# A change to a kernel

A Trainium2 kernel in raw Bass. Each change is traced through the code before it is run; then its result is given, and at the end why.

## The inputs

From the reference program:

~~~python
D_MODEL = 1024
BATCH = 1
SEQ = 1024
DEPTH = 1
HEAD_DIM = 64
N_HEADS_DIL = 8
N_HEADS_SB = 8
DIL_WIDTH = N_HEADS_DIL * HEAD_DIM
SB_WIDTH = N_HEADS_SB * HEAD_DIM
DIL_PATTERNS = ((128, 1), (512, 4), (2048, 16))
BLOCK = 128
ROPE_THETA = 500000.0
ROPE_DIM = HEAD_DIM // 4
N_MEM = 256
N_HEADS_MEM = 4
MEM_HEAD_DIM = 128
MEM_WIDTH = N_HEADS_MEM * MEM_HEAD_DIM
D_FF = -(-(8 * D_MODEL) // (3 * 256)) * 256
IN_COLS = 3 * DIL_WIDTH + 3 * SB_WIDTH + 2 * D_MODEL
RMS_EPS = 1e-6
MAX_POS_OFFSET = 1024
kernel_name = "hybrid_dilated_stickbreak_gated_block"
_drawn_inputs = setup_inputs
def setup_inputs(seed: int = 0) -> dict:
    key = jax.random.key(seed)
    ks = jax.random.split(key, 20)
    def w(k, shape):
        return jax.random.normal(k, shape, jnp.float32) * (shape[-2] ** -0.5)
    def gain(k, shape):
        return 1.0 + 0.01 * jax.random.normal(k, shape, jnp.float32)
    x = jax.random.normal(ks[0], (BATCH, SEQ, D_MODEL), jnp.float32)
    mem = jax.random.normal(ks[1], (BATCH, N_MEM, D_MODEL), jnp.float32)
    offs = jax.random.randint(ks[2], (BATCH, 1), 0, MAX_POS_OFFSET, dtype=jnp.int32)
    positions = offs + jnp.arange(SEQ, dtype=jnp.int32)[None, :]
    return {
        "x": x,
        "mem": mem,
        "positions": positions,
        "g_mix": gain(ks[3], (DEPTH, D_MODEL)),
        "w_in": w(ks[4], (DEPTH, D_MODEL, IN_COLS)),
        "w_up_a": w(ks[5], (DEPTH, DIL_WIDTH, D_MODEL)),
        "w_up_b": w(ks[6], (DEPTH, SB_WIDTH, D_MODEL)),
        "w_out": w(ks[7], (DEPTH, D_MODEL, D_MODEL)),
        "g_mem_q": gain(ks[8], (DEPTH, D_MODEL)),
        "g_mem_kv": gain(ks[9], (DEPTH, D_MODEL)),
        "w_q_mem": w(ks[10], (DEPTH, D_MODEL, MEM_WIDTH)),
        "w_kv_mem": w(ks[11], (DEPTH, D_MODEL, 2 * MEM_WIDTH)),
        "w_o_mem": w(ks[12], (DEPTH, MEM_WIDTH, D_MODEL)),
        "g_ffn": gain(ks[13], (DEPTH, D_MODEL)),
        "w_ffn_gate": w(ks[14], (DEPTH, D_MODEL, D_FF)),
        "w_ffn_up": w(ks[15], (DEPTH, D_MODEL, D_FF)),
        "w_ffn_down": w(ks[16], (DEPTH, D_FF, D_MODEL)),
        "g_final": gain(ks[17], (D_MODEL,)),
    }
def setup_inputs(seed=0):
    import zlib
    import numpy as np
    out = dict(_drawn_inputs(seed))
    spreads = {}
    factors = {'g_mix': 8.0, 'g_mem_q': 8.0, 'g_mem_kv': 8.0, 'g_ffn': 7.79, 'g_final': 5.751}
    for name, (base, spread) in spreads.items():
        noise = np.random.default_rng([zlib.crc32(name.encode()), seed]).standard_normal(out[name].shape)
        drawn = base * np.exp(spread * noise) if base else spread * noise
        out[name] = __import__('jax').numpy.asarray(drawn.astype(out[name].dtype))
    for name, factor in factors.items():
        out[name] = (out[name] * factor).astype(out[name].dtype)
    return out
~~~

## The kernel

This version passes the check below. Parts that the changes do not touch are left out, as marked.

~~~python
from contextlib import ExitStack
import concourse.bass as bass
from concourse import mybir
ALU = mybir.AluOpType
ACT = mybir.ActivationFunctionType
F32 = mybir.dt.float32
F32R = mybir.dt.float32r
I32 = mybir.dt.int32
AX_X = mybir.AxisListType.X
P = 128
T = 1024
D = 1024
KT = D // P
HALF = 512
NB = T // P
HD = 64
PAIRS = 4
NM = 256
# ... lines 19 to 26 left out
CHUNK = 3
CHUNKS_DOWN = 3
DOWN_GROUPS = CHUNKS_DOWN * KT // 2
CW = CHUNK * P
SEVEN_PAIRS = CHUNK * CHUNKS_DOWN
N_TILES = PAIRS * TILES_IN + KT + KT + MH + 2 * MH + KT // 2 + 4 * FPAIRS + 2 * DOWN_GROUPS + 4
# ... lines 33 to 38 stand in the diff
MADE = {"T3": 1, "T1": 2, "T2": 3, "T4": 4}
GROUPS = 2 * FPAIRS
SNAP_BANK = (6, 7, 4, 5)
PLACES = 34
LOADS = 12
# ... lines 44 to 67 left out
CHUNKS = chunks_of("A", range(NB)) + chunks_of("B", reversed(range(NB)))
# ... lines 69 to 75 left out
def opens(s):
    _, b, c, n = CHUNKS[s]
# ... lines 78 to 104 left out
        self.after = {"dve": [[] for _ in range(SLOTS + 2)], "act": [[] for _ in range(SLOTS + 2)]}
# ... lines 106 to 138 left out
HEAD = ("K0", "QA", "KA", "VA", "K1", "K2", "K3", "V0", "V1", "V2", "V3")
HEAD_BANK = {"QA": 0, "KA": 2, "VA": 4}
KV_BANK = (6, 7, 6, 7, 2, 3, 6, 7)
def blk(n, size=P):
    return slice(n * size, (n + 1) * size)
def build(nc, xT, memT, positions, gains, weights, ident_d, rope_d, bias_d, mask_d, outT):
    with ExitStack() as ctx:
# ... lines 146 to 149 left out
        def sem(name):
            return ctx.enter_context(nc.semaphore(name))
# ... lines 152 to 167 left out
        def phase(*tensors):
            with ExitStack() as p:
                return [p.enter_context(nc.sbuf_tensor(n, s, d)) for n, s, d in tensors]
        (sq0, pos_i, ang, rnd, mg_hi, mg_lo, x_f, mem_f, mem_sq, _, mem_r, k_f) = phase(
            ("sq0", [P, 2, T], F32), ("pos_i", [P, T], I32), ("ang", [P, T], F32), ("rnd", [P, 2, T], F32),
            ("mg_hi", [P, KT, NM], F32R), ("mg_lo", [P, KT, NM], F32R), ("x_f", [P, KT, T], F32),
            ("mem_f", [P, KT, NM], F32), ("mem_sq", [P, KT, NM], F32), ("pad_h", [P, 45 * P], F32),
            ("mem_r", [P, NM], F32), ("k_f", [P, NM], F32))
        (_, vm_out, _, km_out) = phase(
            ("pad_x", [P, 12 * T], F32), ("vm_out", [P, 2, 2, MH * P], F32R),
            ("pad_k", [P, 6 * T], F32), ("km_out", [P, 2, MH, NM], F32R))
        (sin_t, cos_t, qkA_q_hi, qkA_q_lo, qkA_k_hi, qkA_k_lo, qkB_q_hi, qkB_q_lo, qkB_k_hi,
         qkB_k_lo, vA, vB, pt, rows, e_row, mask_r, ident_r, _, raw, swap, bias_A, mask_B,
         zero_r, o_low, o_sum) = phase(
            ("sin_m", [P, T], F32), ("cos_m", [P, T], F32),
            *[(f"qk{n}", [P, T], F32R) for n in range(8)],
# ... lines 184 to 186 left out
            ("raw", [P, 3, T], F32), ("swap", [P, T], F32),
            ("bias_A", [P, T], F32), ("mask_B", [P, P], F32), ("zero_r", [P, P], F32R),
# ... lines 189 to 191 left out
        (oa_first,) = phase(("oa_first", [P, 2, T], F32R))
        vA_flat = vA[:].rearrange("p b h a d -> p (b h a d)")
        o_a = [(oa_first[:, 0, :], oa_first[:, 1, :]), (qkA_q_hi[:], qkA_q_lo[:]), (qkA_k_hi[:], qkA_k_lo[:]),
               (vA_flat[:, blk(0, T)], vA_flat[:, blk(1, T)])]
# ... lines 196 to 199 left out
        (m_hi, m_lo, _, g_a, g_b, y_a, y_b) = phase(
            ("m_hi", [P, KT, T], F32R), ("m_lo", [P, KT, T], F32R), ("pad_g", [P, EARLY_H * T + HALF], F32),
            ("g_a", [P, 2, T], F32), ("g_b", [P, 2, T], F32),
            ("y_a", [P, 4, HALF], F32), ("y_b", [P, 2, HALF], F32))
        (_, h, sq, q_t) = phase(
            ("pad_m", [P, 2 * KT * T + HALF], F32), ("h", [P, KT, T], F32), ("sq", [P, T], F32), ("q_t", [P, T], F32))
        (qm_hi, qm_lo, km, vm, p_m, pm_hi, pm_lo) = phase(
            ("qm_hi", [P, MH, T], F32R), ("qm_lo", [P, MH, T], F32R),
            ("km", [P, 2, MH, NM], F32R), ("vm", [P, 2, 2, MH * P], F32R),
            ("p_m", [P, 3, 2, NM], F32), ("pm_hi", [P, 2, 2, 2 * P], F32R), ("pm_lo", [P, 2, 2, 2 * P], F32R))
        (left_b, g_f, u_f, snap, left_2, t_raw) = phase(
            ("left_b", [P, 2, 2, HALF], F32R), ("g_f", [P, 2, T], F32), ("u_f", [P, 2, T], F32),
            ("snap", [P, 4, HALF], F32), ("left_2", [P, 7, 2, HALF], F32R), ("t_raw", [P, 3, HALF], F32))
# ... lines 213 to 218 stand in the diff
                return n_hi[:, r, blk(k, HALF)], n_lo[:, r, blk(k, HALF)]
            if k == 2:
                return left_2[:, r, 0, :], left_2[:, r, 1, :]
            if name in ("A11", "A22"):
                at = blk(name == "A22", HALF)
                return n_hi[:, KT - 1, at], n_lo[:, KT - 1, at]
            t, r = (left_a, int(name[1]) - 1) if name in ("S1", "S2", "S3") else (left_b, int(name == "S4"))
            return t[:, r, 0, :], t[:, r, 1, :]
        def cell(i):
            at = i % PLACES
            if at < 28:
                return left(tuple(LEFT)[at // 4], at % 4)
# ... lines 231 to 239 left out
        def ring(pos):
            return SLOT[pos] // 2, SLOT[pos] % 2 * HALF
# ... lines 242 to 252 left out
        nhi_ready, nlo_ready = sem("nhi_ready"), sem("nlo_ready")
# ... lines 254 to 271 left out
        msq, mmean, mrms_raw, mrms, mg_hi_s, mg_lo_s = (
            sem("msq"), sem("mmean"), sem("mrms_raw"), sem("mrms"), sem("mg_hi_s"), sem("mg_lo_s"))
        r_col_full, r_col_ready, k_f_ready = sem("r_col_full"), sem("r_col_ready"), sem("k_f_ready")
        kv_full, kv_hi_s, kv_lo_s = sem("kv_full"), sem("kv_hi_s"), sem("kv_lo_s")
        ms_full, mx_ready, mp_exp, mr_ready, mp_ready = (
# ... lines 277 to 283 stand in the diff
        a_out, a_in = sem("a_out"), [sem(f"a{o}_in") for o in range(LOADS)]
        hid_sum, h_grown = sem("hid_sum"), sem("h_grown")
        a_hi_s, a_lo_s = sem("a_hi_s"), sem("a_lo_s")
        out_ready, out_ready_p, out_done = sem("out_ready"), sem("out_ready_p"), sem("out_done")
        tail_squared, tail_summed, d_rounded = sem("tail_squared"), sem("tail_summed"), sem("d_rounded")
# ... lines 289 to 293 left out
        B_GATED = B_ROUND + (PAIRS - 1) * BANKS_ROUND + 2 * len(LAST.names)
# ... lines 295 to 316 left out
        DVE_NORMS = ((0, 1, 2, 6, 7), (0, 1, 2, 6, 7))
# ... lines 318 to 329 left out
        def _(sp):
# ... lines 331 to 341 left out
            with sp.Fori(1, W_FF // 2) as i:
                for b in range(2):
                    sp.wait_ge(w_split, i * 2 + (b - 1))
                    src = weights[bass.ds(i * 2 + b, 1), :, :].rearrange("o p n -> p (o n)")
                    sp.dma_start(stage[:, b, :], src).then_inc(w_in_s[b], 16)
# ... lines 347 to 440 left out
            made = 0
            for half, ks in POOL_NORMS:
                for k in ks:
                    made += 1
                    sp.wait_ge(out_ready_p, made)
                    sp.dma_start(outT[k][:, blk(half, HALF)], h[:, k, blk(half, HALF)]).then_inc(out_done, 16)
        @block.gpsimd
        def _(pool):
            def split(b, loaded, tile_free, number):
# ... lines 450 to 458 left out
                for part in range(4):
                    at = blk(part, 2 * P)
                    ins = pool.tensor_tensor(w_lo[:, b, at], stage[:, b, at], w_hi[:, b, at].bitcast(F32), ALU.subtract)
                ins.then_inc(w_split, 1)
            for t in range(len(HEAD)):
                pool.wait_ge(w_rounded, t + 1)
                for part in range(4):
                    at = blk(part, 2 * P)
                    ins = pool.tensor_tensor(w_lo[:, t % 2, at], stage[:, t % 2, at], w_hi[:, t % 2, at].bitcast(F32), ALU.subtract)
# ... lines 468 to 471 left out
                for b in range(2):
                    split(b, i * 16 + 16, i * 2 + b, i * 2 + (b + 1))
            def add_square(q):
                part = rms[:, blk(q % 4 in (1, 2), HALF)]
# ... lines 476 to 489 stand in the diff
                    pool.wait_ge(w_rounded, g * 7 + (W_FF + pos + 1))
                    for part in range(2):
                        at = slice(c + part * 2 * P, c + (part + 1) * 2 * P)
                        ins = pool.tensor_tensor(w_lo[:, b, at], right(name)[:, blk(part, 2 * P)],
                                                 w_hi[:, b, at].bitcast(F32), ALU.subtract)
                    ins.then_inc(w_split, 1)
            def first_split(nth, number):
                for part in range(4):
# ... lines 498 to 502 left out
                    ins = pool.tensor_tensor(w_lo[:, 0, at], stage[:, 0, at], w_hi[:, 0, at].bitcast(F32), ALU.subtract)
# ... lines 504 to 506 left out
            for e in range(7 * DOWN_GROUPS):
                b, c = e % 4 // 2, e % 2 * HALF
                pool.wait_ge(w_rounded, W_RING + e + 1)
                for part in range(2):
                    at = slice(c + part * CW // 2, c + (part + 1) * CW // 2)
                    ins = pool.tensor_tensor(w_lo[:, b, at], right(RIGHT[e % 7])[:, blk(part, CW // 2)],
                                             w_hi[:, b, at].bitcast(F32), ALU.subtract)
# ... lines 514 to 532 left out
        def _(pe):
            def passes(bank, units, mv_hi, mv_lo, which, ks, first, last, wait=None):
                n = 0
                total = len(which) * len(ks)
                for p in which:
                    w = w_lo if p == 2 else w_hi
                    mv = mv_lo if p == 1 else mv_hi
                    for k in ks:
                        if wait and p != 2 and k in (ks[0], ks[-1]):
                            made, count = wait[p]
                            pe.wait_ge(made, count + (k == ks[-1]))
# ... lines 544 to 552 left out
            def product(bank, b, half, which=(0, 1, 2), hi=None, lo=None, wait=None):
                hi, lo = hi or n_hi, lo or n_lo
# ... lines 555 to 591 left out
            def round_(i, plan):
                base = i * N_CHUNKS
                bank = i * BANKS_ROUND + B_ROUND
                def logits(s):
                    m, qb, c, _ = CHUNKS[s]
# ... lines 597 to 624 left out
                def attend(s):
                    m, _, c, n = CHUNKS[s]
# ... lines 627 to 673 left out
            def memory_tile(name):
                index, n = HEAD.index(name), int(name[1])
                pe.wait_ge(w_rounded, index + 1)
                b = index % 2
                if name[0] == "K":
# ... lines 679 to 682 left out
                    for p in range(3):
                        if p == 2:
                            begin_tile(index + 1)
                        first, last = passes(ps[:, KV_BANK[n], 0:NM], lambda k: (b, k * P), lambda k: mg_hi[:, k, :],
                                             lambda k: mg_lo[:, k, :], (p,), range(KT), p == 0, p == 2)
                        if p == 0:
                            first.then_inc(w_begun, 1)
# ... lines 690 to 709 left out
            def head_half(name, half, which=(0, 1, 2)):
                index = HEAD.index(name)
                if name == "VA":
                    pe.wait_ge(xmean_raw, half + 1)
                if which[0] == 0 and half == 0:
                    pe.wait_ge(w_rounded, index + 1)
# ... lines 716 to 722 left out
            def first_tile(name):
                b = HEAD.index(name) % 2
                pe.wait_ge(w_rounded, HEAD.index(name) + 1)
                for n, p in enumerate((0, 2, 1)):
# ... lines 727 to 729 left out
                    for half in range(2):
                        for k in range(KT):
                            if half == 0 and p != 2:
                                pe.wait_ge(nlo_ready if p else nhi_ready, k + 1)
# ... lines 734 to 775 left out
            for n in range(LIFT, KT):
                for half in range(2):
                    c = 2 * (n - LIFT) + half
                    _, last = up_a(n, half, (0, 1, 2), {0: B_GATED - 1, 1: B_GATED}.get(c, B_GATED + c - 3 if c > 3 else None))
# ... lines 780 to 832 left out
            for s in range(MU + 3):
# ... lines 834 to 870 left out
                if s in OM_PARTS:
# ... lines 872 to 878 left out
                    lead, _ = om_unit(0, c, heads, heads[0] == 0, False)
# ... lines 880 to 892 left out
            def seven(g, up, first=False):
                y, z, x = (3, 4, 5) if up else (0, 1, 2)
                for pos, (bank, opening, closing) in enumerate((
                        (y, True, False), (z, True, False), (y, False, False), (z, False, True),
                        (y, False, False), (x, True, True), (y, False, True))):
                    name = ("A11", "S1", "S2", "S4", "S3", "A12", "A22")[pos]
                    b, c = ring(pos)
                    pe.wait_ge(w_split, g * 7 + (W_FF + pos + 1))
                    if pos == 0 and not first:
                        pe.wait_ge(c_read, g * 3 - 3)
                    if pos in (2, 3, 4, 6):
                        pe.wait_ge(snapped, g * 4 + {2: 1, 3: 2, 4: 3, 6: 4}[pos])
# ... lines 905 to 918 stand in the diff
            with pe.Fori(1, FPAIRS) as i:
                seven(i * 2, False)
                seven(i * 2 + 1, True)
            def halves(first, half):
                return lambda k: cell(first + 2 * k + half)[0], lambda k: cell(first + 2 * k + half)[1]
# ... lines 924 to 938 left out
            def seven_down(d):
                g, y, z, x = GROUPS + d, d % 2, 2, 3
                for pos, (bank, opening, closing) in enumerate((
                        (y, True, False), (z, True, False), (y, False, False), (z, False, True),
                        (y, False, False), (x, True, True), (y, False, True))):
                    e = 7 * d + pos
                    b, c = e % 4 // 2, e % 2 * HALF
                    first = 4 + 21 * (d // (KT // 2)) + CHUNK * pos
                    pe.wait_ge(w_split, W_RING + e + 1)
                    if pos == 0 and d < 2:
                        pe.wait_ge(bank_free, B_FF + 14)
                    elif pos == 0:
                        pe.wait_ge(h_grown, 7 * (d - 1))
                    if pos == 1 and d == 0:
                        pe.wait_ge(bank_free, B_FF + 16)
                    elif pos in (1, 5) and d:
                        pe.wait_ge(h_grown, 7 * (d - 1) + {1: 4, 5: 6}[pos])
                    if pos in (2, 3, 4, 6):
                        pe.wait_ge(snapped, g * 4 + {2: 1, 3: 2, 4: 3, 6: 4}[pos])
                    for p, w in enumerate((w_hi, w_hi, w_lo)):
                        if d % (KT // 2) == 0 and p < 2:
                            pe.wait_ge((a_hi_s, a_lo_s)[p], first + CHUNK)
# ... lines 961 to 982 left out
            for n, c in enumerate((0, 2, 3, 1)):
                pe.wait_ge(h_grown, 7 * (DOWN_GROUPS - 1) + {0: 0, 2: 4, 3: 6, 1: 7}[c])
                lead, _ = last_down(c, (0,), False)
# ... lines 986 to 988 left out
            for c in range(2 * KT):
                if c < 4:
                    _, last = last_down(c, (1,), True)
# ... lines 992 to 1003 left out
        def _(act):
# ... lines 1005 to 1013 left out
            def factors(number):
# ... lines 1015 to 1019 left out
                act.activation(rms[:], rms[:], ACT.Exp, scale=-0.5).then_inc(rms_ready, 1)
            def kv_hi(t):
                if t < MH:
                    act.wait_ge(k_f_ready, t + 1)
                    act.activation(km_out[:, 0, t, :], k_f[:], ACT.Copy).then_inc(kv_hi_s, 1)
                else:
# ... lines 1026 to 1028 left out
                    act.activation(vm_out[:, 0, mt, blk(pair, NM)], ps[:, KV_BANK[t], 0:NM], ACT.Copy,
                                   scale=r_col[:, mt:mt + 1]).then_inc(kv_hi_s, 1)
# ... lines 1031 to 1036 left out
            def round_w(t):
# ... lines 1038 to 1041 left out
                act.activation(w_hi[:, b, :], stage[:, b, :], ACT.Copy).then_inc(w_rounded, 1)
            def square(k):
                if k >= 2:
                    act.wait_ge(summed, k)
                act.activation(sq0[:, k % 2, :], x_f[:, k, :], ACT.Square).then_inc(squared, 1)
            round_w(0)
            for k in range(KT):
                act.wait_ge(tile_in[k], 16)
                act.activation(n_hi[:, k, :], x_f[:, k, :], ACT.Copy, scale=gain[:, G_MIX + k:G_MIX + k + 1]
                               ).then_inc(nhi_ready, 1)
                if k == 3:
                    round_w(1)
            for k in range(KT):
# ... lines 1055 to 1057 left out
                if k == 5:
                    act.wait_ge(mrms_raw, 1)
                    step(act.activation(mem_r[:], mem_r[:], ACT.Ln))
                    act.activation(mem_r[:], mem_r[:], ACT.Exp, scale=-0.5).then_inc(mrms, 1)
# ... lines 1062 to 1066 left out
            def round_hi(name):
                m, which = name[1], name[0]
                act.activation(qk[m][0 if which == "Q" else 2][:], raw[:, RAW[name], :], ACT.Copy).then_inc(qk_hi_s, 1)
            def v_hi(m, half, number, b):
                act.wait_ge(vt_full, number)
                act.activation(v_of[m][:, blk(half, 4), :, 0, :],
                               ps[:, b, :].rearrange("p (n h d) -> p n h d", n=4, h=2), ACT.Copy).then_inc(vt_hi_s, 1)
# ... lines 1074 to 1109 left out
            def round_(i, plan):
# ... lines 1111 to 1129 left out
                def scaled(s):
                    act.wait_ge(logits_full, base + (s + 1))
                    act.activation(row_of(s), ps[:, 2:4, 0:width(s)], ACT.Copy, scale=HD ** -0.5).then_inc(logits_free, 1)
                def softplus_rest(s):
# ... lines 1134 to 1138 left out
                    act.activation(e, e, ACT.Exp, scale=-1.0).then_inc(act_step, 1)
# ... lines 1140 to 1149 left out
                for s in range(SLOTS + 2):
# ... lines 1151 to 1155 left out
                    if 0 <= u < N_CHUNKS:
                        n = CHUNKS[u][3]
                        act.wait_ge(pt_full, base + (u + 1))
                        act.activation(pt[:, :, 0:n, 0, :], ps_t[:, :, 0:n, :], ACT.Copy).then_inc(pt_hi_s, 1)
                    u = s - LAG - 1
                    if closes(u):
                        act.wait_ge(av_full, i * QUERIES + (query(u) + 1))
                        act.activation(o_low[:, query(u) % 2, :, :], ps_o[HD:P, query(u) % 2, :, 0, :], ACT.Copy).then_inc(o_low_s, 1)
# ... lines 1164 to 1212 left out
            def round_o_a(k):
                act.wait_ge(oa_in[k], 16)
                act.activation(o_a[k][0], o_a[k][1].bitcast(F32), ACT.Copy).then_inc(oa_hi_s, 1)
# ... lines 1216 to 1220 left out
            def round_o_b(k):
                act.wait_ge(ob_in[k - KT // 2], 16)
                act.activation(n_hi[:, k, :], n_lo[:, k, :].bitcast(F32), ACT.Copy).then_inc(ob_hi_s, 1)
            def store_o(i, s):
                m, qb, _, _ = CHUNKS[s]
# ... lines 1226 to 1232 left out
            act.activation(mask_r[:], mask_B[:], ACT.Copy).then_inc(mask_ready, 1)
            act.activation(ident_r[:], ident[:], ACT.Copy).then_inc(mask_ready, 1)
            act.activation(zero_r[:], ident[:], ACT.Copy, scale=0.0).then_inc(mask_ready, 1)
# ... lines 1236 to 1271 left out
            for j in range(KT):
# ... lines 1273 to 1279 left out
                for half in range(2):
                    act.wait_ge(y_ready, 2 * j + half + 1)
                    act.activation(m_hi[:, j, blk(half, HALF)], y_a[:, (2 * j + half) % 4, :], ACT.Copy).then_inc(m_hi_s, 1)
# ... lines 1283 to 1289 left out
            def next_operand(j, number, g, banks):
# ... lines 1291 to 1295 left out
                act.activation(nj, hj, ACT.Copy, scale=gj).then_inc(nhi_ready, 1)
# ... lines 1297 to 1307 left out
            def q_round(t):
                act.wait_ge(bank_free, B_QM + 2 * t + 2)
                act.activation(qm_hi[:, t, :], q_t[:], ACT.Copy).then_inc(qm_hi_s, 1)
            q_round(0)
            for s in range(MU + 4):
                if s < MU:
                    act.wait_ge(mx_ready, s + 1)
                    for j in range(2):
                        c = 2 * (s % 2) + j
                        ins = act.activation(p_m[:, s % 3, j, :], ps[:, 2 + s % 2, blk(j, NM)], ACT.Exp,
                                             scale=P ** -0.5, bias=stat[:, 1, c:c + 1], accum_out=stat[:, 2, c:c + 1])
# ... lines 1319 to 1327 left out
                if 0 <= u < MU:
                    hd, qp = divmod(u, HU)
                    act.wait_ge(mav_full, u + 1)
                    act.activation(qm_hi[:, hd, blk(qp, 2 * P)], ps[:, 6 + u % 2, 0:2 * P], ACT.Copy).then_inc(om_hi, 1)
                if s % HU == 2 and s // HU + 1 < MH:
                    q_round(s // HU + 1)
            def right_hi(g, pos, first=False):
                name = RIGHT[pos]
                if first and pos < 4:
                    act.wait_ge(w_begun, W_FF + pos // 2)
                elif pos < 3:
                    act.wait_ge(w_begun, g * 7 + (W_FF - 7 + pos + 4 + 2))
                elif pos == 3:
                    act.wait_ge(w_begun, g * 7 + (W_FF - 7 + 3 + 2))
                else:
                    act.wait_ge(w_begun, g * 7 + (W_FF + pos - 4 + 2))
                if name[0] == "T":
# ... lines 1345 to 1347 left out
                b, c = ring(pos)
                act.activation(w_hi[:, b, c:c + HALF], right(name), ACT.Copy).then_inc(w_rounded, 1)
            def residual(n, c):
                j, half = n + 4 * (c // 2), c in (1, 2)
                return h[:, j, blk(half, HALF)], gain[:, G_FFN + j:G_FFN + j + 1]
            def square(n, c):
                q = 4 * n + c
                act.wait_ge(summed, 2 * KT + 1 + max(0, q - 1))
                act.activation(sq[:, blk(q % 2, HALF)], residual(n, c)[0], ACT.Square).then_inc(squared, 1)
            def left_hi(n, name, c=None):
                hi, _ = left(name, n)
                if c is None:
                    act.wait_ge(sum_s, 4 * n + {"S1": 2, "S2": 2, "S3": 3, "S4": 4}[name])
                    act.activation(hi, unrounded(name, n), ACT.Copy).then_inc(nhi_ready, 1)
                else:
                    act.wait_ge(bank_free, B_OM + 4 * n + c + 1)
                    src, g = residual(n, c)
                    act.activation(hi, src, ACT.Copy, scale=g).then_inc(nhi_ready, 1)
            def om_weights(b):
                act.wait_ge(w_in_s[b], W_FF // 2 * 16)
                act.wait_ge(w_begun, W_FF - 2 + b)
                act.activation(w_hi[:, b, :], stage[:, b, :], ACT.Copy).then_inc(w_rounded, 1)
            for n in range(4):
                if n == 2:
                    om_weights(1)
                left_hi(n, "A11", 0)
# ... lines 1374 to 1384 stand in the diff
                if n == 3:
                    right_hi(0, 1, True)
# ... lines 1387 to 1400 stand in the diff
                    act.wait_ge(c_read, g * 3 - 1)
                bank = 3 * up + (which == 1)
                act.activation(snap[:, which, :], ps[:, bank, :], ACT.Copy).then_inc(snapped, 1)
            def silu(g, f):
# ... lines 1405 to 1407 left out
                    act.wait_ge(c_read, g * 3 + 3)
                act.activation(g_f[:, f, :], g_f[:, f, :], ACT.Silu).then_inc(silu_ready, 1)
            def group(g, up, first=False, ending=False):
                begun = first and not up
# ... lines 1412 to 1430 stand in the diff
                right_hi(g + 1, 0)
                if begun:
                    factors(3)
                    act.preload_act_table(ACT.Silu)
                right_hi(g + 1, 1)
                if not up:
# ... lines 1437 to 1439 left out
                if not up:
                    silu(g, 0)
            def cells_hi(cells):
                for i in cells:
                    o = operand_of(i)
                    act.wait_ge(a_in[o % LOADS], loaded(o))
                    act.activation(cell(i)[0], cell(i)[1].bitcast(F32), ACT.Copy).then_inc(a_hi_s, 1)
            def plain_hi(loaded, number, cells):
                act.wait_ge(w_in_s[0], loaded)
                act.wait_ge(w_begun, number - 1)
                act.activation(w_hi[:, 0, 0:HALF], stage[:, 0, 0:HALF], ACT.Copy).then_inc(d_rounded, 1)
                cells_hi(cells)
                act.wait_ge(w_begun, number)
                act.activation(w_hi[:, 0, HALF:], stage[:, 0, HALF:], ACT.Copy).then_inc(w_rounded, 1)
            def down_hi(d, pos):
                e, g, name = 7 * d + pos, GROUPS + d, RIGHT[pos]
# ... lines 1456 to 1459 left out
                if name[0] == "T":
# ... lines 1461 to 1464 left out
                act.activation(w_hi[:, b, c:c + CW], right(name)[:, 0:CW], ACT.Copy).then_inc(w_rounded, 1)
            def down_group(d):
                g, cells = GROUPS + d, HI_CELLS.get(d, {})
                def copy(which, pos):
                    act.wait_ge(prod, g * 7 + (pos + 1))
# ... lines 1470 to 1474 left out
                    act.activation(ps[:, SNAP_BANK[which], :], ps[:, bank, :], ACT.Copy).then_inc(snapped, 1)
# ... lines 1476 to 1489 left out
                down_hi(d + 1, 1)
                cells_hi(cells.get("D", ()))
                down_hi(d + 1, 2)
                cells_hi(cells.get("E", ()))
# ... lines 1494 to 1501 stand in the diff
                group(i * 2, False)
                group(i * 2 + 1, True)
            group(GROUPS - 2, False)
            group(GROUPS - 1, True, ending=True)
# ... lines 1506 to 1514 left out
            def last_factors(half):
# ... lines 1516 to 1518 left out
                act.activation(ps[:, 6 + half, :], part, ACT.Exp, scale=-0.5).then_inc(rms_ready, 1)
                act.wait_ge(rms_ready, 4 + 2 * half)
                act.activation(part, part, ACT.Exp, scale=-0.5).then_inc(rms_ready, 1)
            for c in range(2 * KT):
# ... lines 1523 to 1531 left out
                if j in POOL_NORMS[half][1]:
                    act.activation(h[:, j, blk(half, HALF)], h[:, j, blk(half, HALF)], ACT.Copy,
                                   scale=gain[:, G_FINAL + j:G_FINAL + j + 1]).then_inc(gained, 1)
# ... lines 1535 to 1542 left out
        def _(dve):
# ... lines 1544 to 1557 left out
            for k in range(KT):
                dve.wait_ge(mg_hi_s, k + 1)
                dve.scalar_tensor_tensor(mg_lo[:, k, :], mem_f[:, k, :], gain[:, G_MEMKV + k:G_MEMKV + k + 1],
                                         mg_hi[:, k, :].bitcast(F32), ALU.mult, ALU.subtract).then_inc(mg_lo_s, 1)
# ... lines 1562 to 1590 left out
            for k in range(KT):
                dve.wait_ge(nhi_ready, k + 1)
                dve.scalar_tensor_tensor(n_lo[:, k, :], x_f[:, k, :], gain[:, G_MIX + k:G_MIX + k + 1],
                                         n_hi[:, k, :].bitcast(F32), ALU.mult, ALU.subtract).then_inc(nlo_ready, 1)
# ... lines 1595 to 1622 left out
            def lo_part(name, number, filled):
                dst, hi = qk[name[1]][1 if name[0] == "Q" else 3], qk[name[1]][0 if name[0] == "Q" else 2]
                dve.wait_ge(bank_free, filled)
                dve.wait_ge(qk_hi_s, number)
                dve.tensor_tensor(dst[:], raw[:, RAW[name], :], hi[:].bitcast(F32), ALU.subtract).then_inc(qk_lo_s, 1)
            def rope(src, swapped, follow, parts=range(3)):
                x = raw[:, src, :]
                if 0 in parts:
                    dve.wait_ge(swap_in[src], swapped)
# ... lines 1632 to 1636 left out
            def v_lo(m, half, number, b):
                v = v_of[m][:, blk(half, 4), :, :, :]
                dve.wait_ge(vt_hi_s, number)
                dve.tensor_tensor(v[:, :, :, 1, :], ps[:, b, :].rearrange("p (n h d) -> p n h d", n=4, h=2),
                                  v[:, :, :, 0, :].bitcast(F32), ALU.subtract).then_inc(vt_lo_s, 1)
# ... lines 1642 to 1674 left out
            def o_b_rest(k):
                dve.wait_ge(ob_hi_s, k - KT // 2 + 1)
                dve.tensor_tensor(n_lo[:, k, :], n_lo[:, k, :].bitcast(F32), n_hi[:, k, :].bitcast(F32),
                                  ALU.subtract).then_inc(ob_lo_s, 1)
# ... lines 1679 to 1681 left out
            def round_(i, plan, links):
# ... lines 1683 to 1689 left out
                def biased(s):
                    _, qb, c, _ = CHUNKS[s]
# ... lines 1692 to 1728 left out
                def argument(s):
                    w = width(s)
                    row = rows[:, s % 4, :, 0:w]
                    dve.tensor_tensor(row, row, e_row[:, s % 2, :, 0:w], ALU.subtract).then_inc(arg_ready, 1)
                for s in range(SLOTS + 2):
# ... lines 1734 to 1751 left out
                    if 0 <= u < N_CHUNKS:
                        n = CHUNKS[u][3]
                        dve.wait_ge(pt_hi_s, base + (u + 1))
                        dve.tensor_tensor(pt[:, :, 0:n, 1, :], ps_t[:, :, 0:n, :], pt[:, :, 0:n, 0, :].bitcast(F32),
                                          ALU.subtract).then_inc(pt_lo_s, 1)
# ... lines 1757 to 1798 left out
            def gated_lo(j, half):
                c = 2 * j + half
                dve.wait_ge(m_hi_s, c + 1)
                dve.tensor_tensor(m_lo[:, j, blk(half, HALF)], y_a[:, c % 4, :],
                                  m_hi[:, j, blk(half, HALF)].bitcast(F32), ALU.subtract).then_inc(m_lo_s, 1)
# ... lines 1804 to 1830 left out
            def next_operand(j, number, g, start):
                dve.wait_ge(bank_free, start + 2)
                dve.wait_ge(nhi_ready, number + (KT + 1))
                gj = gain[:, bass.ds(j + g, 1)]
                dve.scalar_tensor_tensor(column(n_lo, j), column(h, j), gj, column(n_hi, j).bitcast(F32),
                                         ALU.mult, ALU.subtract).then_inc(nlo_ready, 1)
# ... lines 1837 to 1862 left out
            def q_split(t):
                dve.wait_ge(bank_free, B_QM + 2 * t + 2)
                dve.wait_ge(qm_hi_s, t + 1)
                dve.tensor_tensor(qm_lo[:, t, :], q_t[:], qm_hi[:, t, :].bitcast(F32), ALU.subtract).then_inc(qm_lo_s, 1)
# ... lines 1867 to 1869 left out
            for s in range(MU + 4):
# ... lines 1871 to 1889 left out
                if 0 <= u < MU:
                    dve.wait_ge(mt_hi, u + 1)
                    dve.tensor_tensor(pm_lo[:, u % 2, :, :], ps[:, 4 + u % 2, :].rearrange("p (m n) -> p m n", m=2),
                                      pm_hi[:, u % 2, :, :].bitcast(F32), ALU.subtract).then_inc(mt_lo, 1)
                u = s - 3
                if 0 <= u < MU:
                    hd, qp = divmod(u, HU)
                    dve.wait_ge(om_hi, u + 1)
                    dve.tensor_tensor(qm_lo[:, hd, blk(qp, 2 * P)], ps[:, 6 + u % 2, 0:2 * P],
                                      qm_hi[:, hd, blk(qp, 2 * P)].bitcast(F32), ALU.subtract).then_inc(om_lo, 1)
# ... lines 1900 to 1904 left out
            def residual(n, c):
                j, half = n + 4 * (c // 2), c in (1, 2)
                return h[:, j, blk(half, HALF)], gain[:, G_FFN + j:G_FFN + j + 1]
            def grow(n, c):
                dve.wait_ge(bank_full, B_OM + 4 * n + c + 1)
                hj, _ = residual(n, c)
                dve.tensor_tensor(hj, ps[:, c, :], hj, ALU.add).then_inc(bank_free, 1)
            def add_square(n, c):
                q = 4 * n + c
                part = rms[:, blk(c in (1, 2), HALF)]
                dve.wait_ge(squared, 2 * KT + q + 1)
                dve.wait_ge(summed, 2 * KT + q + 1)
                dve.tensor_tensor(part, part, sq[:, blk(q % 2, HALF)], ALU.add).then_inc(summed, 1)
            def left_sum(n, name, c, other, op):
                hj, g = residual(n, c)
                dve.wait_ge(bank_free, B_OM + 4 * n + c + 1)
                dve.scalar_tensor_tensor(unrounded(name, n), hj, g, unrounded(other, n), ALU.mult, op).then_inc(sum_s, 1)
            def left_lo(n, name, c=None):
                hi, lo = left(name, n)
                dve.wait_ge(nhi_ready, 2 * KT + 7 * n + SPLIT_AS.index(name) + 1)
                if c is None:
                    ins = dve.tensor_tensor(lo, unrounded(name, n), hi.bitcast(F32), ALU.subtract)
                else:
                    hj, g = residual(n, c)
                    ins = dve.scalar_tensor_tensor(lo, hj, g, hi.bitcast(F32), ALU.mult, ALU.subtract)
                ins.then_inc(nlo_ready, 1)
            def right_sum(g, name, before=None, w=HALF):
                to = right(name)[:, 0:w]
                if name == "T3":
# ... lines 1934 to 1936 left out
                    ins = dve.tensor_tensor(to, right("B22")[:, 0:w], right("B12")[:, 0:w], ALU.subtract)
                elif name == "T1":
                    dve.wait_ge(b11_in, g * 16 + 16)
                    ins = dve.tensor_tensor(to, right("B12")[:, 0:w], right("B11")[:, 0:w], ALU.subtract)
                elif name == "T2":
                    dve.wait_ge(t_made, g * 4 + 1)
                    ins = dve.scalar_tensor_tensor(to, right("T3")[:, 0:w], -1.0, right("B11")[:, 0:w], ALU.mult, ALU.subtract)
# ... lines 1944 to 1950 left out
            for n in range(4):
# ... lines 1952 to 1956 left out
                left_lo(n, "A11", 0)
                grow(n, 2)
                dve.wait_ge(n21_s, n + 1)
                left_sum(n, "S1", 2, "S3", ALU.add)
                dve.wait_ge(sum_s, 4 * n + 1)
                left_sum(n, "S2", 0, "S1", ALU.subtract)
                left_sum(n, "S3", 0, "S3", ALU.subtract)
                left_lo(n, "S1")
                left_lo(n, "S2")
                grow(n, 3)
                dve.wait_ge(nhi_ready, 2 * KT + 7 * n + SPLIT_AS.index("S2") + 1)
# ... lines 1968 to 1977 stand in the diff
                for i in cells:
                    hi, lo = cell(i)
                    dve.wait_ge(a_hi_s, i + 1)
                    dve.tensor_tensor(lo, lo.bitcast(F32), hi.bitcast(F32), ALU.subtract).then_inc(a_lo_s, 1)
            def hidden_sums(p, stored):
# ... lines 1983 to 1987 left out
                dve.tensor_tensor(sq[:, HALF:], a11, sq[:, 0:HALF], ALU.subtract).then_inc(hid_sum, 1)
                dve.tensor_tensor(a21, a11, a21, ALU.subtract).then_inc(hid_sum, 1)
# ... lines 1990 to 1993 left out
            def group(g, up, first=False, ending=False, sums=None):
                y, z, x = (3, 4, 5) if up else (0, 1, 2)
                dst = u_f if up else g_f
                def factor(f, half):
                    return g_f[:, f, blk(half, HALF)] if up else rms[:, blk(half, HALF)]
                def scale(f, half):
                    part = dst[:, f, blk(half, HALF)]
                    return dve.tensor_tensor(part, part, factor(f, half), ALU.mult)
                if up:
# ... lines 2003 to 2008 left out
                    elif not first:
# ... lines 2010 to 2030 left out
                scale(1, 1).then_inc(tile1_made, 1)
# ... lines 2032 to 2055 left out
            def down_group(d):
# ... lines 2057 to 2064 left out
                def grow_product(f, half, pos, bank):
                    dve.wait_ge(prod, g * 7 + pos + 1)
# ... lines 2067 to 2106 left out
            first = list(DVE_NORMS[0])
# ... lines 2108 to 2116 left out
def weight_stream(np, w_in, w_up_a, w_up_b, w_out, w_q_mem, w_kv_mem, w_o_mem, w_ffn_gate, w_ffn_up, w_ffn_down):
# ... lines 2118 to 2120 left out
    first, second = (tiles(values[n:n + D // 2], NM) for n in (0, D // 2))
# ... lines 2122 to 2133 left out
    for up, order in ((up_a, (*range(LIFT, KT), *range(LIFT))), (up_b, range(KT))):
# ... lines 2135 to 2195 left out
~~~

## The check

Each version is built for the chip and then run in the instruction-level simulator with its race detector on. The run must end, and the outputs must be finite and agree with the reference within bounds. A version can fail by a data race, a semaphore race, a deadlock, NaN or inf, wrong values, a read of memory that it has not written, or a refusal by the build. The simulator fills memory that was never written with NaN and refuses most reads of bytes that still belong to an earlier tile. The race detector takes semaphore waits and drains, with what follows from them, as order. Queue order serves between TensorE's matmuls and transposes, except in the row-tile case below; on another engine it does not order a compute instruction's write after an earlier compute instruction's read, whatever the distance. It also counts as data races, when nothing orders them, two engines on one PSUM bank and 32-partition quadrant, reads included; two matmuls from different row tiles of one tiling mode into one bank and quadrant; and two Pool instructions in which different Q7 cores both read or both write the same 16 partitions, the cores being counted from each operand's start partition. A wait on an engine's compute instruction covers its earlier compute instructions. Most reads of SBUF or PSUM bytes last written under another tensor's name are refused, padding included.

## Change 1, to the kernel above

~~~diff
--- before.py
+++ after.py
@@ -33,6 +33,7 @@
 G_MIX, G_MEMQ, G_MEMKV, G_FFN, G_FINAL = (KT * n for n in range(5))
 LEFT = {"A11": 0, "S1": 1, "S2": 2, "S4": 3, "S3": 4, "A12": 5, "A22": 6}
 SPLIT_AS = tuple(LEFT)
+POOL_LO = ("A12", "A22")
 QUARTERS = ("A11", "A21", "A22", "A12")
 RIGHT = ("B11", "T1", "T2", "B22", "T3", "B21", "T4")
 SLOT = (0, 1, 2, 3, 0, 1, 2)
@@ -213,6 +214,7 @@
         (_, left_a) = phase(("pad_l", [P, 25 * T + HALF], F32), ("left_a", [P, 3, 2, HALF], F32R))
         _, cells_g, cells_u, cells_s = phase(
             ("pad_c", [P, 2 * T], F32), *[(f"cells_{n}", [P, 2, 2, HALF], F32R) for n in "gus"])
+        (_, normed) = phase(("pad_n", [P, 25 * T + HALF], F32), ("normed", [P, 3, 2, HALF], F32))
         def left(name, k):
             r = LEFT[name]
             if k < 2:
@@ -277,7 +279,7 @@
             sem("ms_full"), sem("mx_ready"), sem("mp_exp"), sem("mr_ready"), sem("mp_ready"))
         mt_full, mt_hi, mt_lo, mav_full, om_hi, om_lo = (
             sem("mt_full"), sem("mt_hi"), sem("mt_lo"), sem("mav_full"), sem("om_hi"), sem("om_lo"))
-        n21_s, sum_s = sem("n21_s"), sem("sum_s")
+        n21_s, sum_s, nlo_pool, normed_s = sem("n21_s"), sem("sum_s"), sem("nlo_pool"), sem("normed_s")
         b11_in, f2_in, b21_in, t_made = sem("b11_in"), sem("f2_in"), sem("b21_in"), sem("t_made")
         prod, snapped, c_read = sem("prod"), sem("snapped"), sem("c_read")
         c22_made, tile1_made, silu_ready, gr_made = sem("c22_made"), sem("tile1_made"), sem("silu_ready"), sem("gr_made")
@@ -476,14 +478,20 @@
                 pool.wait_ge(squared, 2 * KT + q + 1)
                 pool.wait_ge(summed, 2 * KT + q + 1)
                 pool.tensor_tensor(part, part, sq[:, blk(q % 2, HALF)], ALU.add).then_inc(summed, 1)
+            def lows(n):
+                for m, name in enumerate(POOL_LO):
+                    hi, lo = left(name, n)
+                    pool.wait_ge(normed_s, 2 * n + m + 1)
+                    pool.wait_ge(nhi_ready, 2 * KT + 7 * n + SPLIT_AS.index(name) + 1)
+                    pool.tensor_tensor(lo, normed[:, n, m, :], hi.bitcast(F32), ALU.subtract).then_inc(nlo_pool, 1)
             for b in range(2):
                 pool.wait_ge(w_rounded, W_FF - 1 + b)
                 for part in range(4):
                     at = blk(part, 2 * P)
                     ins = pool.tensor_tensor(w_lo[:, b, at], stage[:, b, at], w_hi[:, b, at].bitcast(F32), ALU.subtract)
                 ins.then_inc(w_split, 1)
-                for q in (range(3), range(3, 8))[b]:
-                    add_square(q)
+                for n in ((0,), (1, 2))[b]:
+                    lows(n)
             with pool.Fori(0, GROUPS) as g:
                 for pos, name in enumerate(RIGHT):
                     b, c = ring(pos)
@@ -905,14 +913,16 @@
                     for p, w in enumerate((w_hi, w_hi, w_lo)):
                         for k in range(4):
                             if first and not up and k in (0, 3) and p < 2:
-                                made = 7 * k + SPLIT_AS.index(name) + 1 if k else 21
+                                made = (7, 5)[p] * k + SPLIT_AS.index(name) + 1 if k else (21, 15)[p]
                                 pe.wait_ge((nhi_ready, nlo_ready)[p], 2 * KT + made)
+                                if p and k == 0:
+                                    pe.wait_ge(nlo_pool, 6)
                             ins = pe.matmul(ps[:, bank, :], w[:, b, c + k * P:c + (k + 1) * P], left(name, k)[p == 1],
                                             start=(opening and p == 0 and k == 0), stop=(closing and p == 2 and k == 3), skip_group_check=True)
                             if p == 0 and k == 0:
                                 ins.then_inc(w_begun, 1)
                     ins.then_inc(prod, 1)
-                    if first and not up and pos == 4:
+                    if first and not up and pos == 6:
                         mean(4 * KT + 1)
             seven(0, False, True)
             seven(1, True, True)
@@ -1374,11 +1384,10 @@
                 src, g = residual(n, 1)
                 act.wait_ge(bank_free, B_OM + 4 * n + 2)
                 act.activation(unrounded("S3", n), src, ACT.Copy, scale=g).then_inc(n21_s, 1)
-                if n == 1:
-                    square(0, 0)
-                    square(0, 1)
                 if n == 3:
                     right_hi(0, 0, True)
+                if n == 3:
+                    act.wait_ge(nlo_pool, 6)
                 left_hi(n, "S1")
                 if n == 0:
                     om_weights(0)
@@ -1387,14 +1396,11 @@
                 left_hi(n, "S2")
                 left_hi(n, "S4")
                 left_hi(n, "S3")
-                left_hi(n, "A12", 3)
-                left_hi(n, "A22", 2)
-                if n == 1:
-                    square(0, 2)
-                    square(0, 3)
-                if n == 2:
-                    for c in range(4):
-                        square(1, c)
+                for m, (name, c) in enumerate((("A12", 3), ("A22", 2))):
+                    left_hi(n, name, c)
+                    if n < 3:
+                        src, g = residual(n, c)
+                        act.activation(normed[:, n, m, :], src, ACT.Copy, scale=g).then_inc(normed_s, 1)
             def snapshot(g, up, which, pos, first=False):
                 act.wait_ge(prod, g * 7 + (pos + 1))
                 if which == 0 and not first:
@@ -1412,19 +1418,28 @@
                 snapshot(g, up, 0, 0, begun)
                 right_hi(g, 4)
                 if begun:
-                    square(2, 2)
-                    square(2, 3)
+                    square(0, 2)
+                    square(0, 3)
+                    square(1, 0)
+                    square(1, 1)
                 snapshot(g, up, 1, 1)
                 right_hi(g, 5)
                 if begun:
-                    square(3, 0)
-                    square(3, 1)
+                    square(1, 2)
+                    square(1, 3)
+                    square(2, 0)
+                    square(2, 1)
                 snapshot(g, up, 2, 2)
                 right_hi(g, 6)
                 if begun:
+                    square(2, 2)
+                    square(2, 3)
+                    square(3, 0)
+                    square(3, 1)
+                snapshot(g, up, 3, 4)
+                if begun:
                     square(3, 2)
                     square(3, 3)
-                snapshot(g, up, 3, 4)
                 if ending:
                     plain_hi(W_FF // 2 * 16 + 16, W_DOWN, range(2))
                     return
@@ -1494,8 +1509,8 @@
                 down_hi(d + 1, 3)
             right_hi(0, 2, True)
             right_hi(0, 3, True)
-            square(2, 0)
-            square(2, 1)
+            square(0, 0)
+            square(0, 1)
             group(0, False, True)
             group(1, True, True)
             with act.Fori(1, FPAIRS - 1) as i:
@@ -1968,10 +1983,11 @@
                 left_sum(n, "S4", 3, "S2", ALU.add)
                 left_lo(n, "S4")
                 left_lo(n, "S3")
-                left_lo(n, "A12", 3)
-                left_lo(n, "A22", 2)
+                if n == 3:
+                    left_lo(n, "A12", 3)
+                    left_lo(n, "A22", 2)
             right_sum(0, "T4")
-            for n in (2, 3):
+            for n in range(4):
                 for c in range(4):
                     add_square(n, c)
             def cells_lo(cells):
~~~

### Trace

1. The diff, hunk by hunk.
   - `POOL_LO` is a new constant.
   - `normed` is a new tensor [P,3,2,HALF] F32 behind `pad_n` of 25T+HALF words.
   - Two new semaphores appear: `nlo_pool` and `normed_s`.
   - Pool gains `lows(n)`, which replaces its eight `add_square` calls. It reads `normed` and hi and writes lo for A12 and A22, n=0..2.
   - PE `seven` gets new `nlo_ready` counts (15, then 5k+index+1) and a `nlo_pool` wait. `mean(4*KT+1)` moves from pos 4 to pos 6.
   - ACT loses its squares in the n loop, waits for `nlo_pool` 6 at n=3, and writes `normed` for n<3. All 16 squares now surround group 0.
   - DVE makes A12/A22 lows only at n=3 and adds all 16 squares.

2. Place of `normed`. `phase` closes its stack on return, so phases overlay one base. `pad_n` equals `pad_l` and `normed` has the size of `left_a` (12288 bytes per partition), so the two cover the same bytes, 25.5T to 28.5T in words/T. The peak does not grow. Does `left_a` hold live data meanwhile? `left` returns n_hi/n_lo for k<2 and `left_2` for k=2; only k=3 with S1, S2, S3 reaches `left_a`. At n=3 ACT runs `act.wait_ge(nlo_pool, 6)` before `left_hi(n, "S1")`, and six Pool lows (2 × 3) are all the reads of `normed`. DVE's `left_lo` into `left_a` waits `nhi_ready` from those later ACT writes. Later reads of `left_a` therefore follow writes under its own name.

3. What lay in those bytes before? `h` spans 16.5T–24.5T, `sq` 24.5T–25.5T, `q_t` 25.5T–26.5T. `normed[:,0]` is exactly `q_t`. Its readers are ACT `q_round` and DVE `q_split`. ACT's own queue does not order a write after an earlier read, so a wait is needed: `q_split` waits `qm_hi_s`, so DVE follows ACT's read, and ACT's `left_hi` waits `bank_free` of a later DVE `grow`. Both reads precede the first `normed` write.

4. Could the raw sums `unrounded(name, n)` lie in these bytes? ACT writes `unrounded("S3", 3)` before the new wait. The definition is left out. The surrounding waits are suggestive: S1's rounding waits `sum_s` 4n+2 rather than 4n+1, so it avoids reading S1 beside DVE's S2 sum, and the S4 sum waits for S2's rounding. Read-against-read separation is what PSUM banks need, which the Trainium skill states in its PSUM page. Nor is it the lo place of S2, since `left_lo(n, "S2")` precedes the S4 sum that reads S2. No printed line puts it on `normed`.

5. Pool operands. `normed`, `hi.bitcast(F32)` and `lo` are SBUF, all [P,HALF] from partition 0, so each core keeps its partitions. The form matches the existing `w_lo` subtraction. Values: `normed` is h·g from ACT Copy with the same gain that hi used, so lo = h·g − hi as before.

6. Producer order. ACT at n emits A12 hi, `normed` m=0, A22 hi, `normed` m=1. `lows(0)` waits `normed_s` 1, 2 and `nhi_ready` 2KT+6, 2KT+7. `lows(2)` waits 5, 6 and 2KT+20, 2KT+21. The counts match. The h reads follow `bank_free` B_OM+4n+4, then +3, both already met. n_lo and `left_2` lo had PE readers in earlier stages; the `normed_s` wait carries ACT's `bank_free` wait, hence DVE's `bank_full` wait on PE after those reads.

7. Is there a cycle among Pool, ACT and PE? Pool splits om tile b=0 before `lows(0)`, so PE tile n=2 does not wait on lows. `lows(0)` needs ACT's n=0 end, which comes after `om_weights(0)`. Split b=1 needs `om_weights(1)` at the start of n=2, which waits `w_begun` W_FF−1, fed by split b=0. `lows(1)` and `lows(2)` follow split b=1, so PE's n=3 tile has its weights. ACT's wait of 6 at n=3 depends only on ACT up to n=2 and Pool. No cycle appears.

8. PE counts. DVE now increments `nlo_ready` five times for n=0,1,2 (15 in all), then A11, S1, S2, S4, S3, A12, A22 at n=3. For k=3 and p=1 the wait is 2KT+15+index+1, in that order; for A22 it is 2KT+22, the final value. At k=0 it is 2KT+15 plus `nlo_pool` 6, which covers the Pool lows for k=0,1,2. `w_begun` fires at p=0, k=0, before that wait.

9. Waits removed with DVE's A12/A22 lows at n<3. They included `nhi_ready` for indices 5 and 6. Reuse of the raw sums needs S1, S2, S4 and S3 read by ACT; `left_lo(n, "S3")` still waits index 4. ACT's next `n21_s` write waits `bank_free` B_OM+4(n+1)+2, after DVE's remaining lows. The order survives.

10. Squares. Old: Pool q=0..7, DVE q=8..15. New: DVE 0..15. `add_square` q waits `squared` and `summed` 2KT+q+1. ACT's `square` q waits 2KT+1+max(0,q−1): q=2 waits 2KT+2, after add 0; q=15 waits 2KT+15, after add 13. Two halves of `sq` suffice. The starting 2KT+1 comes from left-out lines, as it did for Pool's q=0. ACT emits (0,0),(0,1), then 4, 4, 4 and 2: sixteen, in q order.

11. Does group 0 stall? `square(0,2)` follows `right_hi(g, 4)` and needs DVE past `right_sum(0, "T4")`; before the change `square(2,2)` had that place and need. The last squares follow snapshot 3, which needs `prod` 5. PE reaches pos 4 with `snapped` 3, and pos 6 with `snapped` 4, before `mean`. `mean` at pos 6 needs `summed` 4KT+1 = 2KT+17, the value after q=15. `right_hi(1, 0)` waits `w_begun` W_FF+6, pos 5 begun, ahead of `mean`; `factors(3)` then waits for the mean. Had `mean` stayed at pos 4 it would still not block `prod` 5, since that increment precedes it.

12. The mean's PSUM bank is left out. Group 0 fills banks 0–2 and group 1 fills 3–5. `right_hi(1, 0)` precedes `factors(3)` in both versions, so the old code already let group 1 start beside the mean's reader. No printed line shows a new conflict.

13. Forecast: no fault follows from the printed lines. The riskiest access is `normed` over `left_a`, closed by `act.wait_ge(nlo_pool, 6)` at n=3 ahead of S1's rounding. The residual risk lies in the left-out places of the raw sums and the mean's bank. The version should pass.

Verdict before the run: it passes the check (chance of passing: 83 in 100).

### Result

The version passed the check. It also gave the right result on a Trainium2 chip.

## Why change 1 passed

A near version failed with a data race:

~~~text
RaceCondition: Single-core race (core 0)
WRITE(left_a) without proper synchronization with prior op READ(normed) which is Pool instruction #414, but this WRITE is only synchronized with Pool instructions through #413.
Prior Instruction I-695 :  PL TensorTensor wait:S[nhi_ready]>=29 out=[dt.float32r@n_lo_set+5632:[[8192, 128], [1, 512]]] in=[dt.float32@normed_set+1024:[[3072, 128], [1, 512]], dt.float32@n_hi_set+5632:[[8192, 128], [1, 512]]] op=AluOpType.subtract  update:S[nlo_pool]++1
[cut]
~~~

From that version to this one:

~~~diff
--- before.py
+++ after.py
@@ -1387,4 +1387,6 @@
                 if n == 3:
                     right_hi(0, 0, True)
+                if n == 3:
+                    act.wait_ge(nlo_pool, 6)
                 left_hi(n, "S1")
                 if n == 0:
~~~

The risk is that `normed` and `left_a` are the same bytes: their pads are both 25 * T + HALF and both are [P, 3, 2, HALF]. At n=3 ACT starts writing S1, S2 and S3 into `left_a`. Pool may still be reading `normed` for its lows. `act.wait_ge(nlo_pool, 6)` closes this, because six increments, two for each n of 0, 1 and 2, are all of Pool's reads of `normed`.

The near version lacks only that wait. Its message names a READ of `normed` at offset 1024, which is n=1, m=0. Its wait is `nhi_ready` 29 = 16 + 7 + 5 + 1, so the read is A12 in `lows(1)`, Pool #414. Offset 1024 of `left_a` is S2's hi, so the unprinted writer is likely ACT's `left_hi(n, "S2")` at n=3.

The order reached only #413. That is likely the last instruction of the b=1 split, which stands just before `lows(1)`. Older `w_begun` waits in `right_hi` thus probably covered `lows(0)`, but not `lows(1)` or `lows(2)`.

The deciding rule is the check's: semaphore waits and what follows from them give order. `nhi_ready` runs from ACT to Pool and cannot order ACT's later write behind Pool's read.

The trace in hindsight. Step 2 decided it: the shared bytes, the six reads and the wait before S1's rounding are all right. One statement in step 7 is false: that ACT's wait of 6 "depends only on ACT up to n=2 and Pool". ACT's own path to it also waits `w_begun`, which PE increments, and `bank_free`, which DVE's `grow` increments. No cycle followed from that.

Step 4 on the place of the raw sums, step 7 on PE's om tiles, step 10 on the starting `summed` value and step 12 on the mean's bank rested on left-out lines or inference. The pass settles them for the simulator, and the chip gave the right result too. Step 3 treated the earlier tenant of `normed[:, 0]` only.

To carry over. When a temporary is overlaid on a buffer that another engine fills later, check that waits or drains, or what follows from them, order the later writer after the temporary's last reader, and count every one of its reads; an older wait may cover only the first of them.
